# A change to a kernel

A Trainium2 kernel in Tile for eight cores. Each change is traced through the code before it is run; then its result is given, and at the end why.

## The inputs

From the reference program:

~~~python
D_MODEL = 1024
BATCH = 1
SEQ = 1024
DEPTH = 1
D_CONV = D_MODEL // 2
CONV_GROUPS = 8
CONV_WIDTH = 3
N_HEADS = 8
HEAD_DIM = 64
N_KV = 2
HPG = N_HEADS // N_KV
D_ATTN = N_HEADS * HEAD_DIM
D_MIX = D_CONV + D_ATTN
KV_DIM = N_KV * HEAD_DIM
CMP_LEN = 32
CMP_STRIDE = 16
CMP_HIDDEN = 2 * HEAD_DIM
SEL_LEN = 64
TOP_N = 16
WINDOW = 512
Q_BLOCK = 128
D_FF = -(-8 * D_MODEL // (3 * 256)) * 256
D_IN = 3 * D_CONV + D_ATTN + 6 * KV_DIM + 3 * N_HEADS
NEG = -1e30
FORCE = 1e9
kernel_name = "hybrid_conv_nsa_sandwich_adaln"
_drawn_inputs = setup_float32
def setup_float32(seed: int = 0) -> dict:
    key = jax.random.key(0)
    ks = jax.random.split(key, 24)
    f32 = jnp.float32
    L = DEPTH
    def nrm(k, shape, s):
        return jax.random.normal(k, shape, f32) * s
    def gain(k, shape):
        return 1.0 + 0.02 * jax.random.normal(k, shape, f32)
    return {
        "x": nrm(ks[0], (BATCH, SEQ, D_MODEL), 1.0),
        "c": nrm(ks[1], (BATCH, D_MODEL), 1.0),
        "w_mod": nrm(ks[2], (L, D_MODEL, 6 * D_MODEL), 0.5 * D_MODEL ** -0.5),
        "b_mod": nrm(ks[3], (L, 6 * D_MODEL), 0.01),
        "g_pre_mix": gain(ks[4], (L, D_MODEL)),
        "w_in": nrm(ks[5], (L, D_MODEL, D_IN), D_MODEL ** -0.5),
        "conv_w": nrm(ks[6], (L, CONV_WIDTH, D_CONV), CONV_WIDTH ** -0.5),
        "pos_cmp": nrm(ks[7], (L, CMP_LEN, HEAD_DIM), 0.1),
        "w_ck1": nrm(ks[8], (L, CMP_LEN, HEAD_DIM, CMP_HIDDEN), (CMP_LEN * HEAD_DIM) ** -0.5),
        "w_ck2": nrm(ks[9], (L, CMP_HIDDEN, HEAD_DIM), CMP_HIDDEN ** -0.5),
        "w_cv1": nrm(ks[10], (L, CMP_LEN, HEAD_DIM, CMP_HIDDEN), (CMP_LEN * HEAD_DIM) ** -0.5),
        "w_cv2": nrm(ks[11], (L, CMP_HIDDEN, HEAD_DIM), CMP_HIDDEN ** -0.5),
        "g_conv_out": gain(ks[12], (L, D_CONV)),
        "g_attn_out": gain(ks[13], (L, D_ATTN)),
        "w_out": nrm(ks[14], (L, D_MIX, D_MODEL), D_MIX ** -0.5),
        "g_post_mix": gain(ks[15], (L, D_MODEL)),
        "g_pre_ffn": gain(ks[16], (L, D_MODEL)),
        "w_gate": nrm(ks[17], (L, D_MODEL, D_FF), D_MODEL ** -0.5),
        "w_up": nrm(ks[18], (L, D_MODEL, D_FF), D_MODEL ** -0.5),
        "w_down": nrm(ks[19], (L, D_FF, D_MODEL), D_FF ** -0.5),
        "g_post_ffn": gain(ks[20], (L, D_MODEL)),
    }
def setup_float32(seed=0):
    import zlib
    import numpy as np
    out = dict(_drawn_inputs(seed))
    spreads = {}
    factors = {'b_mod': 3.569,
     'g_pre_mix': 6.708,
     'pos_cmp': 3.848,
     'g_conv_out': 28.447,
     'g_attn_out': 28.659,
     'g_post_mix': 8.0,
     'g_pre_ffn': 22.236,
     'g_post_ffn': 35.063}
    for name, (base, spread) in spreads.items():
        noise = np.random.default_rng([zlib.crc32(name.encode()), seed]).standard_normal(out[name].shape)
        drawn = base * np.exp(spread * noise) if base else spread * noise
        out[name] = __import__('jax').numpy.asarray(drawn.astype(out[name].dtype))
    for name, factor in factors.items():
        out[name] = (out[name] * factor).astype(out[name].dtype)
    return out
def setup_inputs():
    return {k: jnp.asarray(v).astype(jnp.bfloat16) for k, v in setup_float32(0).items()}
~~~

## The kernel

This version passes the check below. Parts that the changes do not touch are left out, as marked.

~~~python
from contextlib import ExitStack
import numpy as np
from concourse import mybir
import concourse.bass as bass
from concourse.libnrt import PhysicalAddress, logical_to_physical_core_id, get_dma_mask_from_physical
RG = [list(range(8))]
ALL = ("core_a", "core_b", "hbm")
NEGV = -1e30
F32 = mybir.dt.float32
BF = mybir.dt.bfloat16
FP = mybir.dt.float16
AF = mybir.ActivationFunctionType
OP = mybir.AluOpType
AX = mybir.AxisListType
# ... lines 15 to 25 left out
def _tables():
# ... lines 27 to 32 left out
    for h in range(8):
        sl = 2.0 ** -(h + 1)
# ... lines 35 to 50 left out
def _targets(arm):
    me = int(arm) % 128
    r = arm.logical % 8
    base = arm.logical - r
    def to(d):
        ph = logical_to_physical_core_id(base + d, 0)
        mask = 0xFFFF if d == r else get_dma_mask_from_physical(me, ph)
        return PhysicalAddress.from_phys(ph).pnc, mask
    def back(d):
        ph = logical_to_physical_core_id(base + d, 0)
        return 0xFFFF if d == r else get_dma_mask_from_physical(ph, me)
    return r, to, back
def kernel(tc, ins, outs):
    nc = tc.nc
    PE, ACT, DVE, POOL, SP = nc.tensor, nc.scalar, nc.vector, nc.gpsimd, nc.sync
    out = outs[0]
    aug_d = nc.inline_tensor(_tables())
    def after(i, *deps):
        for d in deps:
            tc.add_manual_dep(i.ins, d.ins.name,
                              mybir.DependencyInfo(mybir.DependencyClass.Sync, mybir.DependencyReason.DATA),
                              reason="pacing of the weight loads")
    with ExitStack() as st:
        wp = st.enter_context(tc.sbuf_pool(name="wp", bufs=1))
        ap = st.enter_context(tc.sbuf_pool(name="ap", bufs=1))
        wk = st.enter_context(tc.sbuf_pool(name="wk", bufs=2))
        pp = st.enter_context(tc.psum_pool(name="pp", bufs=3))
        po = st.enter_context(tc.psum_pool(name="po", bufs=1))
        st.enter_context(tc.manual_schedule())
        def ps(name, shape=(128, 512), dt=F32):
            return pp.tile(list(shape), dt, name=name, tag="ps")
        def ps2(name, tag):
            return po.tile([128, 8, 128], F32, name=name, tag=tag)
        def T(shape, dt, name, tag=None):
            return ap.tile(list(shape), dt, name=name, tag=tag or name)
        ACT.preload_act_table_set(LNEXP)
        cT = T([128, 1], BF, "cT")
        SP.dma_start(out=cT[:], in_=ins["c"][0, :].rearrange("(p o) -> p o", o=1))
        wm1 = wp.tile([128, 2048], BF, name="wm1", tag="wm1")
        SP.dma_start(out=wm1[:], in_=ins["w_mod"][0, :, 0:2048])
        xin = T([128, 1024], BF, "xin")
        SP.dma_start(out=xin[:], in_=ins["x"][0, :, :])
        vecr = T([100, 128], BF, "vecr")
        def vload(eng, nm, r0, n):
            eng.dma_start(out=vecr[r0:r0 + n, :], in_=ins[nm][0, :].rearrange("(r p) -> r p", p=128))
        vload(SP, "b_mod", 0, 48)
        vload(SP, "g_pre_mix", 48, 8)
        win_v = ins["w_in"][0].rearrange("(k p) n -> p k n", p=128)
        def wload(name, lo, hi, tag, gate=None):
            t = wp.tile([128, 8, hi - lo], BF, name=name, tag=tag)
            i = SP.dma_start(out=t[:], in_=win_v[:, :, lo:hi])
# ... lines 102 to 130 stand in the diff
            ACT.activation(dst, dst, AF.Exp, scale=-1.0)
            DVE.tensor_scalar(dst, dst, 1.0, None, OP.add)
            DVE.reciprocal(dst, dst)
        def rstd_of(ss, n, scale, name):
            r = wk.tile([128, n], F32, name="r_" + name)
            ACT.activation(r[:], ss, AF.Ln, scale=scale, bias=epsc[:])
            ACT.activation(r[:], r[:], AF.Exp, scale=-0.5)
            return r
        th = T([128, 1], F32, "th")
        sigmoid(th[:], cT[:])
        sT = T([128, 2], BF, "sT")
        DVE.tensor_tensor(th[:], th[:], cT[:], OP.mult)
        DVE.tensor_copy(sT[:, 0:1], th[:])
# ... lines 144 to 153 stand in the diff
            with tc.collective(replica_groups=RG, shared_outs=[sg[:]], sems=1) as cc:
                (s,) = cc.sems
                inc = cc.remote_dma_broadcast_einops(sg[:], sm[:], remote_sem=s, repeat="R p f -> S p R f")
                cc.wait_inc(s, inc, acquire=[sg[:]])
            return sg
        def mod_sum(sg, n, name):
# ... lines 160 to 190 stand in the diff
        A1 = T([128, 8], F32, "A1")
# ... lines 192 to 201 stand in the diff
        t4 = T([128, 8, 128], FP, "t4", "t4")
# ... lines 203 to 212 stand in the diff
        aff(cmq[:], zer8[:, :, 0:64], [[128, 8], [-16, 64]], -31, 1, OP.is_ge, NEGV)
        cmT = T([128, 8, 128], BF, "cmT", "cmT")
        aff(cmT[:], zer8[:], [[128, 8], [1, 128]], -31, -16, OP.is_ge, NEGV)
        POOL.memset(cmT[:, 0, 0:31], 0.0)
# ... lines 217 to 223 stand in the diff
        POOL.memset(vcs[:, 64:65], 1.0)
        hal = T([128, 9, 8], BF, "hal")
        POOL.memset(hal[:, 0, :], 0.0)
# ... lines 227 to 265 stand in the diff
        with tc.collective(replica_groups=RG, shared_outs=[recv[0:64], kcv[:], V[:]], sems=3) as cc:
            s1, s2, s3 = cc.sems
            i1 = cc.remote_dma_broadcast_einops(recv[0:64].rearrange("p a b c -> p a (b c)"),
                                                t1[:].rearrange("p a b c -> p a (b c)"), remote_sem=s1, rearrange=A2A)
            i2 = cc.remote_dma_broadcast_einops(kcv[:], t4[:], remote_sem=s2, rearrange=A2A)
            i3 = cc.remote_dma_broadcast_einops(V[:], t2[:], remote_sem=s3, rearrange=A2A)
# ... lines 272 to 281 stand in the diff
            dst = ps2(f"s1{b}", "s1a" if b == 1 else "s1b")
            if j not in nms:
                nms[j] = wk.tile([128, 3], FP, name="nm", bufs=5)
            first = None
            for c0 in range(0, n, 4):
                c1 = min(c0 + 4, n)
                mks = [(i, m_diag if lo + i == j else m_far) for i in range(c0, c1)
                       if lo + i == j or (b == 2 and lo + i == j - 4)]
                mm = PE.matmul(dst[:, c0:c1, :], qj, recv[:, lo + c0:lo + c1, b, :], start=True, stop=not mks)
# ... lines 291 to 356 stand in the diff
            ssy = wk.tile([128, 6], F32, name="ssy")
            eng.tensor_tensor(sq[:, 0:n, :], Yf[:, lo:hi, :], Yf[:, lo:hi, :], OP.mult)
            DVE.tensor_reduce(ssy[:, 0:n], sq[:, 0:n, :], AX.X, OP.add)
            r = rstd_of(ssy[:, 0:n], n, 1.0 / 64, f"a{n}")
            eng.tensor_tensor(ysend[:, lo:hi, :], Yf[:, lo:hi, :], r[:, :, None].broadcast_to([128, n, 64]), OP.mult)
        first_qk = p1_qk(7, 1)
        p1_qk(7, 2)
        cb = T([128, 2], F32, "cb")
        for b in (0, 1):
            pb = ps("pb")
            for l in range(32):
                PE.matmul(pb[:, 0:1], w1[64 * b:64 * b + 64, l, :], posT[64 * b:64 * b + 64, l:l + 1],
# ... lines 369 to 394 left out
        after(SP.dma_start(out=wm2[:], in_=ins["w_mod"][0, :, 2048:6144]), first_qk)
# ... lines 396 to 405 left out
        bs = T([128, 4, 128], BF, "bs")
        yc = T([128, 4, 128], F32, "yc")
        ysq = T([128, 4, 128], BF, "ysq")
        yT = T([128, 8, 128], BF, "yT")
        mh = T([128, 40], F32, "mh")
        def fill_mod():
# ... lines 412 to 415 left out
        def fill_c():
# ... lines 417 to 420 left out
        def fill_v():
            pvv = ps("pvv", (128, 4, 128))
            for i in range(4):
                proj(w_v, i * 128, pvv[:, i, :])
            DVE.tensor_tensor(z[:, :, 2:130], cs[:], pvv[:], OP.mult)
            DVE.tensor_copy(mh[:, 32:40].rearrange("p (a b) -> p a b", a=4), z[:, :, 128:130])
        def fill_b():
            pbb = ps("pbb", (128, 4, 128))
            for i in range(4):
                proj(w_b, i * 128, pbb[:, i, :])
            ACT.copy(bs[:], pbb[:])
# ... lines 432 to 493 stand in the diff
                for i in range(4):
                    dg = wk.tile([128, 128], BF, name="dg", bufs=4)
                    DVE.tensor_scalar(dg[:], ident, gc[:, hf * 4 + i:hf * 4 + i + 1], None, OP.mult)
                    PE.matmul(pg[:, i * 128:(i + 1) * 128], ones[:], dg[:], start=True, stop=True)
                ACT.copy(g[:, hf * 512:(hf + 1) * 512], pg[:])
            return g
        pym = ps2("pym", "s1a")
        pymv = [pym[:, 0:4, :].rearrange("p a b -> p (a b)"), pym[:, 4:8, :].rearrange("p a b -> p (a b)")]
# ... lines 502 to 516 stand in the diff
        FG = [(0, 4), (4, 4), (8, 3)]
        gv = ins["w_gate"][0].rearrange("(k p) n -> p k n", p=128)
        uv = ins["w_up"][0].rearrange("(k p) n -> p k n", p=128)
        dv = ins["w_down"][0].rearrange("(t p) d -> p t d", p=128)
        w_g, w_u, w_d = [], [], []
        def load_gu(i, gate=None):
            f0, n = FG[i]
            tg = wp.tile([128, 8, n * 128], BF, name=f"wg{i}", tag=f"wg{i}")
            tu = wp.tile([128, 8, n * 128], BF, name=f"wu{i}", tag=f"wu{i}")
            d = SP.dma_start(out=tg[:], in_=gv[:, :, f0 * 128:(f0 + n) * 128])
            if gate is not None:
                after(d, gate)
            SP.dma_start(out=tu[:], in_=uv[:, :, f0 * 128:(f0 + n) * 128])
# ... lines 530 to 539 stand in the diff
                DVE.tensor_tensor(t[:, sl], pys[hf], g[:, sl], OP.mult)
            s1_ = wk.tile([128, 1], F32, name="ss1")
            DVE.tensor_tensor(s1_[:], ss[:, 0:1], ss[:, 1:2], OP.add)
            r = rstd_of(s1_[:], 1, 1.0 / 1024, "p")
# ... lines 544 to 572 stand in the diff
            n = len(ts)
            for w, p in ((w_g, pg), (w_u, pu)):
                for x, t in enumerate(ts):
                    wt, i = w[t // 4], t % 4
                    if t < 2:
# ... lines 578 to 598 stand in the diff
                    td = wp.tile([128, n, 1024], BF, name=f"wd{f0}", tag=tag)
                    SP.dma_start(out=td[:], in_=dv[:, f0:f0 + n, :])
                    for i in range(n):
# ... lines 602 to 650 stand in the diff
~~~

## The check

Each version is built for the chip and then run in the instruction-level simulator with its race detector on. The run must end, and the outputs must be finite and agree with the reference within bounds. A version can fail by a data race, a semaphore race, a deadlock, NaN or inf, wrong values, a read of memory that it has not written, or a refusal by the build. The simulator fills memory that was never written with NaN and refuses most reads of bytes that still belong to an earlier tile. Tile gives a tile its slot at its first write; tiles of one tag take their slots in the order in which the code first writes them, while other ready work may be reordered; a deadlock over slots is found when the kernel is built. The race detector takes semaphore waits and drains, with what follows from them, as order. Queue order serves between TensorE's matmuls and transposes, except in the row-tile case below; on another engine it does not order a compute instruction's write after an earlier compute instruction's read, whatever the distance. It also counts as data races, when nothing orders them, two engines on one PSUM bank and 32-partition quadrant, reads included; two matmuls from different row tiles of one tiling mode into one bank and quadrant; and two Pool instructions in which different Q7 cores both read or both write the same 16 partitions, the cores being counted from each operand's start partition. A wait on an engine's compute instruction covers its earlier compute instructions. Most reads of SBUF or PSUM bytes last written under another tensor's name are refused, padding included.

## Change 1, to the kernel above

~~~diff
--- before.py
+++ after.py
@@ -102,29 +102,21 @@
             if gate is not None:
                 after(i, gate)
             return t
-        w_q = wload("w_q", 1536, 2048, "wA")
-        vload(SP, "g_pre_ffn", 56, 8)
-        vload(SP, "g_post_mix", 64, 8)
-        vload(SP, "g_post_ffn", 72, 8)
-        vload(SP, "g_conv_out", 80, 4)
-        SP.dma_start(out=vecr[84:96, :], in_=ins["conv_w"][0].rearrange("w (r p) -> (w r) p", p=128))
-        vload(SP, "g_attn_out", 96, 4)
         posr = T([32, 2, 64], BF, "posr")
-        SP.dma_start(out=posr[:], in_=ins["pos_cmp"][0][:, None, :].broadcast_to([32, 2, 64]))
         ones = T([128, 128], BF, "ones")
         DVE.memset(ones[:], 1.0)
         epsc = T([128, 1], F32, "epsc")
         DVE.memset(epsc[:], EPS)
         onef = T([128, 1], F32, "onef")
         DVE.memset(onef[:], 1.0)
-        zer = T([128, 128], BF, "zer")
+        zer = T([128, 512], BF, "zer")
         DVE.memset(zer[:], 0.0)
         identb = T([128, 128], BF, "identb")
         ident = identb[:]
         identf = T([128, 128], FP, "identf")
         def aff(dst, src, pattern, base, cm, op, fill):
             POOL.affine_select(dst, src, pattern, op, fill, base=base, channel_multiplier=cm)
-        aff(ident, zer[:], [[-1, 128]], 0, 1, OP.not_equal, 1.0)
+        aff(ident, zer[:, 0:128], [[-1, 128]], 0, 1, OP.not_equal, 1.0)
         DVE.tensor_copy(identf[:], ident)
         def sigmoid(dst, src, scale=1.0):
             DVE.tensor_scalar(dst, src, scale, -80.0, OP.mult, OP.max)
@@ -144,10 +136,11 @@
         DVE.tensor_tensor(sT[:, 1:2], th[:], sT[:, 0:1], OP.subtract)
         def mod_mm(w, n, name):
             p = ps("p" + name)
-            for i in range(n):
-                PE.matmul(p[:, 2 * i:2 * i + 2], w[:, i * 128:(i + 1) * 128], sT[:], start=True, stop=True)
+            for x in range(n):
+                mm = PE.matmul(p[:, 2 * x:2 * x + 2], w[:, x * 128:(x + 1) * 128], sT[:], start=True, stop=True)
+                i = i if x else mm
             sm = T([128, n], F32, "sm" + name)
-            i = DVE.tensor_reduce(sm[:], p[:, 0:2 * n].rearrange("p (n t) -> p n t", t=2), AX.X, OP.add)
+            DVE.tensor_reduce(sm[:], p[:, 0:2 * n].rearrange("p (n t) -> p n t", t=2), AX.X, OP.add)
             return sm, i
         def mod_gather(sm, n, name):
             sg = T([128, 8, n], F32, "sg" + name)
@@ -160,31 +153,55 @@
             mo = T([128, n], F32, "mo" + name)
             DVE.tensor_reduce(mo[:], sg[:].rearrange("p r f -> p f r"), AX.X, OP.add)
             return mo
-        sm1, sm1i = mod_mm(wm1, 16, "m1")
+        def warm(n):
+            p = ps("warm")
+            for i in range(n):
+                PE.matmul(p[:], zer[:, 0:128], zer[:], start=True, stop=True)
+        sm1, mm1i = mod_mm(wm1, 16, "m1")
+        w_q = wload("w_q", 1536, 2048, "wA", gate=mm1i)
         sg1 = mod_gather(sm1, 16, "m1")
-        w_kv = wload("w_kv", 2048, 2840, "wE", gate=sm1i)
+        w_kv = wload("w_kv", 2048, 2840, "wE")
         pid = SP.partition_id()
-        recv = T([71, 8, 3, 128], FP, "recv")
+        recv = T([128, 8, 3, 128], FP, "recv")
+        DVE.memset(recv[64:128], 0.0)
         SP.dma_start(out=recv[64:71].rearrange("p a b c -> p (a b c)"),
                      in_=aug_d[bass.ds(pid, 1), :, 0:3072].rearrange("a p f -> (a p) f"))
-        kc = T([71, 128], FP, "kc")
+        kc = T([128, 128], FP, "kc")
+        DVE.memset(kc[:], 0.0)
         SP.dma_start(out=kc[64:71, :], in_=aug_d[bass.ds(pid, 1), :, 3072:3200].rearrange("a p f -> (a p) f"))
+        w1 = wp.tile([128, 32, 128], BF, name="w1", tag="w1")
+        SP.dma_start(out=w1[0:64], in_=ins["w_ck1"][0].rearrange("l d h -> d l h"))
+        SP.dma_start(out=w1[64:128], in_=ins["w_cv1"][0].rearrange("l d h -> d l h"))
+        vecr2 = T([44, 128], BF, "vecr2")
+        def vload2(nm, r0, n):
+            SP.dma_start(out=vecr2[r0:r0 + n, :], in_=ins[nm][0, :].rearrange("(r p) -> r p", p=128))
+        SP.dma_start(out=posr[:], in_=ins["pos_cmp"][0][:, None, :].broadcast_to([32, 2, 64]))
+        vload2("g_pre_ffn", 0, 8)
+        vload2("g_post_mix", 8, 8)
+        vload2("g_post_ffn", 16, 8)
+        vload2("g_conv_out", 24, 4)
+        SP.dma_start(out=vecr2[28:40, :], in_=ins["conv_w"][0].rearrange("w (r p) -> (w r) p", p=128))
+        vload2("g_attn_out", 40, 4)
+        w2 = T([128, 2, 64], BF, "w2")
+        SP.dma_start(out=w2[:, 0, :], in_=ins["w_ck2"][0])
+        SP.dma_start(out=w2[:, 1, :], in_=ins["w_cv2"][0])
         junk = T([128, 1024], BF, "junk")
         ss0 = T([128, 1], F32, "ss0")
         ACT.activation(junk[:], xin[:], AF.Square, accum_out=ss0[:])
         rx = rstd_of(ss0[:], 1, 1.0 / 1024, "x")
         xn = T([128, 1024], FP, "xn")
         DVE.tensor_scalar(xn[:], xin[:], rx[:], None, OP.mult)
-        ptx = ps("ptx", (128, 8, 128), FP)
-        for i in range(8):
-            PE.transpose(ptx[:, i, :], xn[:, i * 128:(i + 1) * 128], identf[:])
+        def transpose8(src):
+            pts = [ps("ptx", (128, 8, 128), FP), ps("ptx", (128, 8, 128), FP)]
+            for i in range(8):
+                PE.transpose(pts[i // 4][:, i % 4, :], src[:, i * 128:(i + 1) * 128], identf[:])
+            return pts
+        ptx = transpose8(xn)
+        warm(8)
         pv = ps("pv", (128, 1024), BF)
-        PE.transpose(pv[:, 0:100], vecr[:], ident[0:100, 0:100])
-        PE.transpose(pv[:, 128:160], posr[:].rearrange("p a b -> p (a b)"), ident[0:32, 0:32])
-        vec = T([128, 100], F32, "vec")
-        DVE.tensor_copy(vec[:], pv[:, 0:100])
-        posT = T([128, 32], BF, "posT")
-        DVE.tensor_copy(posT[:], pv[:, 128:160])
+        PE.transpose(pv[:, 0:56], vecr[0:56, :], ident[0:56, 0:56])
+        vec = T([128, 56], F32, "vec")
+        DVE.tensor_copy(vec[:], pv[:, 0:56])
         mo1 = mod_sum(sg1, 16, "m1")
         mc1 = T([128, 16], F32, "mc1")
         DVE.tensor_tensor(mc1[:], mo1[:], vec[:, 0:16], OP.add)
@@ -192,10 +209,10 @@
         DVE.scalar_tensor_tensor(A1[:], mc1[:, 8:16], 1.0, vec[:, 48:56], OP.add, OP.mult)
         def evac_T(dst, pt, A, B):
             for i in range(8):
-                if i % 2 == 0:
-                    DVE.tensor_scalar(dst[:, i, :], pt[:, i, :], A[:, i:i + 1], B[:, i:i + 1], OP.mult, OP.add)
+                if i < 4:
+                    DVE.tensor_scalar(dst[:, i, :], pt[0][:, i, :], A[:, i:i + 1], B[:, i:i + 1], OP.mult, OP.add)
                 else:
-                    ACT.activation(dst[:, i, :], pt[:, i, :], AF.Identity, scale=A[:, i:i + 1], bias=B[:, i:i + 1])
+                    ACT.activation(dst[:, i, :], pt[1][:, i - 4, :], AF.Identity, scale=A[:, i:i + 1], bias=B[:, i:i + 1])
         hT = T([128, 8, 128], FP, "hT")
         evac_T(hT, ptx, A1, mc1[:, 0:8])
         t1 = T([64, 8, 3, 128], FP, "t1", "t1")
@@ -203,10 +220,10 @@
         t2 = T([128, 8, 133], BF, "t2")
         masks = T([128, 4, 128], BF, "masks")
         m_diag, m_far, mT_diag, mT_far = [masks[:, i, :] for i in range(4)]
-        aff(m_diag, zer[:], [[-1, 128]], 0, 1, OP.is_ge, NEGV)
-        aff(m_far, zer[:], [[1, 128]], 0, -1, OP.is_gt, NEGV)
-        aff(mT_diag, zer[:], [[1, 128]], 0, -1, OP.is_ge, NEGV)
-        aff(mT_far, zer[:], [[-1, 128]], 0, 1, OP.is_gt, NEGV)
+        aff(m_diag, zer[:, 0:128], [[-1, 128]], 0, 1, OP.is_ge, NEGV)
+        aff(m_far, zer[:, 0:128], [[1, 128]], 0, -1, OP.is_gt, NEGV)
+        aff(mT_diag, zer[:, 0:128], [[1, 128]], 0, -1, OP.is_ge, NEGV)
+        aff(mT_far, zer[:, 0:128], [[-1, 128]], 0, 1, OP.is_gt, NEGV)
         cmq = T([128, 8, 64], BF, "cmq", "cmq")
         zer8 = T([128, 8, 128], BF, "zer8", "x2")
         POOL.memset(zer8[:], 0.0)
@@ -217,7 +234,6 @@
         anyv = T([128, 1], F32, "anyv")
         aff(anyv[:], onef[:], [[1, 1]], -31, 1, OP.is_ge, 0.0)
         aff(cmq[:, 0, :], cmq[:, 0, :], [[0, 64]], -31, 1, OP.is_ge, 0.0)
-        POOL.memset(kc[0:64, :], 0.0)
         POOL.memset(t2[:, :, 64:65], 1.0)
         POOL.memset(t2[:, :, 129:130], 1.0)
         vcs = T([64, 65], BF, "vcs")
@@ -227,39 +243,44 @@
         def proj(w, c0, dst):
             for k in range(8):
                 PE.matmul(dst, w[:, k, c0:c0 + 128], hT[:, k, :], start=(k == 0), stop=(k == 7))
-        pq = ps("pq", (128, 4, 128))
+        pq = ps2("pq", "s1a")
         for i in range(4):
-            proj(w_q, i * 128, pq[:, i, :])
-            ACT.mul(t1[:, 2 * i, 0, :], pq[0:64, i, :], 0.125)
-            DVE.tensor_scalar(t1[:, 2 * i + 1, 0, :], pq[64:128, i, :], 0.125, None, OP.mult)
+            proj(w_q, i * 128, pq[:, 2 * i - i % 2, :])
+            if i % 2:
+                for half in (0, 1):
+                    src, dst = pq[64 * half:64 * half + 64, 4 * (i // 2):4 * (i // 2) + 2, :], t1[:, 2 * i - 2 + half:2 * i + 2:2, 0, :]
+                    if i == 1:
+                        ACT.mul(dst, src, 0.125)
+                    else:
+                        DVE.tensor_scalar(dst, src, 0.125, None, OP.mult)
         def rep(src):
             return src[:, None, :].broadcast_to([64, 4, 128])
-        pk = ps("pk", (128, 4, 128))
-        for b, c0 in ((0, 256), (1, 512)):
-            proj(w_kv, c0, pk[:, b, :])
-            DVE.tensor_copy(t1[:, 0:4, b + 1, :], rep(pk[0:64, b, :]))
-            ACT.copy(t1[:, 4:8, b + 1, :], rep(pk[64:128, b, :]))
-        pk2 = ps("pk2", (128, 4, 128))
-        for b, c0 in ((0, 0), (1, 128)):
-            proj(w_kv, c0, pk2[:, b, :])
-            DVE.tensor_copy(t4[64 * b:64 * b + 64, 0:4, :], rep(pk2[0:64, b, :]))
-            ACT.copy(t4[64 * b:64 * b + 64, 4:8, :], rep(pk2[64:128, b, :]))
-        pvs = ps("pvs", (128, 2, 152))
+        warm(6)
+        pk = ps2("pk", "s1b")
+        for b, c0, eng in ((0, 256, DVE.tensor_copy), (1, 512, ACT.copy)):
+            p = pk[:, 4 * b, :]
+            proj(w_kv, c0, p)
+            eng(t1[:, 0:4, b + 1, :], rep(p[0:64]))
+            eng(t1[:, 4:8, b + 1, :], rep(p[64:128]))
+        for b, c0, eng in ((0, 0, DVE.tensor_copy), (1, 128, ACT.copy)):
+            p = ps("pk2")[:, 0:128]
+            proj(w_kv, c0, p)
+            eng(t4[64 * b:64 * b + 64, 0:4, :], rep(p[0:64]))
+            eng(t4[64 * b:64 * b + 64, 4:8, :], rep(p[64:128]))
+        pvs = [ps("pvs"), ps("pvw")]
         for b, c0, n in ((1, 640, 152), (0, 384, 128)):
             for k in range(8):
-                PE.matmul(pvs[:, b, 0:n], hT[:, k, :], w_kv[:, k, c0:c0 + n], start=(k == 0), stop=(k == 7))
+                PE.matmul(pvs[b][:, 0:n], hT[:, k, :], w_kv[:, k, c0:c0 + n], start=(k == 0), stop=(k == 7))
         gth = T([128, 24], F32, "gth")
-        sigmoid(gth[:], pvs[:, 1, 128:152])
+        sigmoid(gth[:], pvs[1][:, 128:152])
+        warm(4)
+        pv2 = ps("pv2", (128, 1024), BF)
+        PE.transpose(pv2[:, 0:32], posr[:].rearrange("p a b -> p (a b)"), ident[0:32, 0:32])
+        PE.transpose(pv2[:, 32:76], vecr2[:], ident[0:44, 0:44])
         for b, eng in ((1, ACT.copy), (0, DVE.tensor_copy)):
             eng(t2[:, :, 65 * b:65 * b + 64].rearrange("p (g n) f -> p g n f", g=2),
-                pvs[:, b, 0:128].rearrange("p (g f) -> p g f", g=2)[:, :, None, :].broadcast_to([128, 2, 4, 64]))
-        t2i = DVE.tensor_copy(t2[:, :, 130:133], gth[:].rearrange("p (h c) -> p h c", c=3))
-        w1 = wp.tile([128, 32, 128], BF, name="w1", tag="w1")
-        after(SP.dma_start(out=w1[0:64], in_=ins["w_ck1"][0].rearrange("l d h -> d l h")), t2i)
-        SP.dma_start(out=w1[64:128], in_=ins["w_cv1"][0].rearrange("l d h -> d l h"))
-        w2 = T([128, 2, 64], BF, "w2")
-        SP.dma_start(out=w2[:, 0, :], in_=ins["w_ck2"][0])
-        SP.dma_start(out=w2[:, 1, :], in_=ins["w_cv2"][0])
+                pvs[b][:, 0:128].rearrange("p (g f) -> p g f", g=2)[:, :, None, :].broadcast_to([128, 2, 4, 64]))
+        DVE.tensor_copy(t2[:, :, 130:133], gth[:].rearrange("p (h c) -> p h c", c=3))
         kcv = T([128, 8, 128], FP, "kcv", "kcv")
         V = T([128, 8, 133], BF, "V")
         A2A = "R p S f -> S p R f"
@@ -272,10 +293,17 @@
             cc.wait_inc(s1, i1, acquire=[recv[0:64]])
             cc.wait_inc(s2, i2, acquire=[kcv[:]])
             cc.wait_inc(s3, i3, acquire=[V[:]])
-        nms = {}
+        posT = T([128, 32], BF, "posT")
+        DVE.tensor_copy(posT[:], pv2[:, 0:32])
+        vc2 = T([128, 44], F32, "vc2")
+        DVE.tensor_copy(vc2[:], pv2[:, 32:76])
+        cdiag = T([128, 12, 128], BF, "cdiag")
+        for i in range(12):
+            POOL.tensor_scalar(cdiag[:, i, :], ident, vc2[:, 28 + i:29 + i], None, OP.mult)
+        nms, S1 = {}, {}
         def lo_of(b, j):
             return 0 if b == 1 else max(0, j - 4)
-        def p1_qk(j, b):
+        def p1_qk(j, b, with_c=False):
             qj = recv[:, j, 0, :]
             lo = lo_of(b, j)
             n = j + 1 - lo
@@ -291,66 +319,71 @@
                 first = first or mm
                 for x, (i, mk) in enumerate(mks):
                     PE.matmul(dst[:, i, :], ident, mk, start=False, stop=(x == len(mks) - 1))
+            if b == 2:
+                S1[j] = dst
+            red_c = p1_c(j) if with_c else None
             DVE.tensor_reduce(nms[j][:, b:b + 1], dst[:, 0:n, :].rearrange("p a b -> p (a b)"), AX.X, OP.max, negate=True)
+            if red_c:
+                red_c()
             return first
-        def p1_c(j):
+        def p1_c(j, own_bank=False):
             qj = recv[:, j, 0, :]
-            pc_ = ps("s1c")
+            pc_ = ps("s1c")[:, 0:128] if own_bank else S1[j][:, 5, :]
             PE.matmul(pc_[:, 0:63], qj, kc[:, 0:63], start=True, stop=False)
             PE.matmul(pc_[:, 0:63], ident, cmq[:, j, 0:63], start=False, stop=True)
-            DVE.tensor_reduce(nms[j][:, 0:1], pc_[:, 0:63], AX.X, OP.max, negate=True)
+            return lambda: DVE.tensor_reduce(nms[j][:, 0:1], pc_[:, 0:63], AX.X, OP.max, negate=True)
         def put_m(j):
             pn = ps("pn", (128, 1024), FP)
             PE.transpose(pn[0:3, 0:128], nms[j][:], identf[:])
             DVE.tensor_copy(recv[64:67, j, 0, :], pn[0:3, 0:128])
         Yf = T([128, 8, 64], F32, "Yf")
         ysend = T([128, 8, 64], BF, "ysend")
-        def p2(j, extra):
+        units = []
+        for j in range(7, -1, -1):
+            tiles = [(0, 0)] + [(b, i) for b in (1, 2) for i in range(lo_of(b, j), j + 1)]
+            units += [(j, x, tiles[x:x + 4], x + 4 >= len(tiles)) for x in range(0, len(tiles), 4)]
+        es, os_ = {}, {}
+        def score(g):
+            j, _, u, _ = units[g]
             qj = recv[:, j, 0, :]
-            o = po.tile([128, 3, 65], F32, name="o", tag="o")
-            tiles = [(0, 0)] + [(b, i) for b in (1, 2) for i in range(lo_of(b, j), j + 1)]
-            units = [tiles[x:x + 4] for x in range(0, len(tiles), 4)]
-            es = []
-            def score(u):
-                p = ps("s2", (128, 4, 128))
-                e = wk.tile([128, 4, 128], BF, name="e", bufs=5)
-                for x, (b, i) in enumerate(u):
-                    if b == 0:
-                        lhsT, mk = kc[:], cmT[:, j, :]
-                    else:
-                        lhsT = recv[:, i, b, :]
-                        mk = mT_diag if i == j else (mT_far if b == 2 and i == j - 4 else None)
-                    PE.matmul(p[:, x, :], lhsT, qj, start=True, stop=(mk is None))
-                    if mk is not None:
-                        PE.matmul(p[:, x, :], ident, mk, start=False, stop=True)
-                ACT.activation(e[:, 0:len(u), :], p[:, 0:len(u), :], AF.Exp)
-                es.append(e)
-            def sums(n):
-                for x, (b, i) in enumerate(units[n]):
-                    if b == 0:
-                        PE.matmul(o[:, 0, :], es[n][0:63, x, :], vcs[0:63, :], start=True, stop=True)
-                    else:
-                        PE.matmul(o[:, b, :], es[n][:, x, :], V[:, i, 65 * b - 65:65 * b], start=(i == lo_of(b, j)),
-                                  stop=(i == j))
-            score(units[0])
-            for n in range(len(units)):
-                if n + 1 < len(units):
-                    score(units[n + 1])
-                for f in extra[n:n + 1] if n < len(units) - 1 else extra[n:]:
-                    f()
-                sums(n)
+            p = ps("s2", (128, 4, 128))
+            e = wk.tile([128, 4, 128], BF, name="e", bufs=4)
+            for x, (b, i) in enumerate(u):
+                if b == 0:
+                    lhsT, mk = kc[:], cmT[:, j, :]
+                else:
+                    lhsT = recv[:, i, b, :]
+                    mk = mT_diag if i == j else (mT_far if b == 2 and i == j - 4 else None)
+                PE.matmul(p[:, x, :], lhsT, qj, start=True, stop=(mk is None))
+                if mk is not None:
+                    PE.matmul(p[:, x, :], ident, mk, start=False, stop=True)
+            ACT.activation(e[:, 0:len(u), :], p[:, 0:len(u), :], AF.Exp)
+            es[g] = e
+        def sums(g):
+            j, x0, u, last = units[g]
+            if x0 == 0:
+                os_[j] = po.tile([128, 3, 65], F32, name="o", tag="o")
+            o = os_[j]
+            for x, (b, i) in enumerate(u):
+                if b == 0:
+                    PE.matmul(o[:, 0, :], es[g][0:63, x, :], vcs[0:63, :], start=True, stop=True)
+                else:
+                    PE.matmul(o[:, b, :], es[g][:, x, :], V[:, i, 65 * b - 65:65 * b], start=(i == lo_of(b, j)),
+                              stop=(i == j))
+            if last:
+                osb = wk.tile([128, 3, 65], F32, name="osb")
+                ACT.copy(osb[:], o[:])
+                combine(j, osb, DVE if j == 0 else POOL)
+        def combine(j, osb, eng):
             co = wk.tile([128, 3], F32, name="co")
-            DVE.reciprocal(co[:], o[:, :, 64])
-            osb = wk.tile([128, 3, 64], F32, name="osb")
-            ACT.copy(osb[:], o[:, :, 0:64])
-            return co, osb
-        def combine(j, co, osb, eng):
+            DVE.reciprocal(co[:], osb[:, :, 64])
             eng.tensor_tensor(co[:], co[:], V[:, j, 130:133], OP.mult)
             if j == 0:
                 eng.tensor_tensor(co[:, 0:1], co[:, 0:1], anyv[:], OP.mult)
-            eng.tensor_tensor(osb[:], osb[:], co[:, :, None].broadcast_to([128, 3, 64]), OP.mult)
-            eng.tensor_tensor(osb[:, 0, :], osb[:, 0, :], osb[:, 1, :], OP.add)
-            eng.tensor_tensor(Yf[:, j, :], osb[:, 0, :], osb[:, 2, :], OP.add)
+            ow = osb[:, :, 0:64]
+            eng.tensor_tensor(ow, ow, co[:, :, None].broadcast_to([128, 3, 64]), OP.mult)
+            eng.tensor_tensor(osb[:, 0, 0:64], osb[:, 0, 0:64], osb[:, 1, 0:64], OP.add)
+            eng.tensor_tensor(Yf[:, j, :], osb[:, 0, 0:64], osb[:, 2, 0:64], OP.add)
         def ynorm(lo, hi, eng):
             n = hi - lo
             sq = wk.tile([128, 6, 64], F32, name="sq")
@@ -432,62 +465,64 @@
         mg = T([128, 9, 40], F32, "mg")
         POOL.memset(mg[:, 0, :], 0.0)
         pidp = POOL.partition_id()
+        pidv = DVE.partition_id()
         def gather_mh():
             with tc.collective(replica_groups=RG, shared_outs=[mg[:, 1:9, :]], sems=1) as cc:
                 (s,) = cc.sems
                 inc = cc.remote_dma_broadcast_einops(mg[:, 1:9, :], mh[:], remote_sem=s, repeat="R p f -> S p R f")
                 cc.wait_inc(s, inc, acquire=[mg[:, 1:9, :]])
-        def cw(v0):
-            return vec[:, v0:v0 + 4][:, :, None].broadcast_to([128, 4, 128])
-        tmp = T([128, 4, 128], F32, "ctmp")
-        def conv_taps():
             POOL.tensor_copy(z[:, :, 0:2], mg[:, bass.ds(pidp, 1), 32:40].rearrange("p o (a b) -> p (o a) b", a=4))
-            POOL.tensor_tensor(yc[:], z[:, :, 0:128], cw(84), OP.mult)
-            POOL.tensor_tensor(tmp[:], z[:, :, 1:129], cw(88), OP.mult)
-            POOL.tensor_tensor(yc[:], yc[:], tmp[:], OP.add)
-            POOL.tensor_tensor(tmp[:], z[:, :, 2:130], cw(92), OP.mult)
-            POOL.tensor_tensor(yc[:], yc[:], tmp[:], OP.add)
-        p1_c(7)
-        p1_c(6)
+        p1_c(7, True)()
+        p1_c(6, True)()
         put_m(7)
-        fills = {5: fill_mod, 4: fill_c, 3: fill_v}
-        for j in range(7, -1, -1):
-            extra = []
-            if j >= 2:
-                extra = [lambda j=j: p1_qk(j - 2, 1), lambda j=j: p1_qk(j - 2, 2), lambda j=j: p1_c(j - 2)]
-            if j >= 1:
-                extra.append(lambda j=j: put_m(j - 1))
-            if j in fills:
-                extra.append(fills[j])
-            co, osb = p2(j, extra)
-            combine(j, co, osb, DVE if j == 0 else POOL)
-            if j == 2:
-                gather_mh()
+        put_m(6)
+        work = {5: [fill_mod], 4: [fill_c], 3: [fill_v]}
+        todo = []
+        LAG = 2
+        for g in range(len(units) + LAG):
+            if g < len(units):
+                j, x0, _, _ = units[g]
+                if x0 == 0:
+                    if j >= 2:
+                        todo += [lambda j=j: p1_qk(j - 2, 1), lambda j=j: p1_qk(j - 2, 2, True)]
+                    if j <= 5:
+                        put_m(j)
+                    todo += work.get(j, [])
+                score(g)
+            if todo:
+                todo.pop(0)()
+            if g >= LAG:
+                sums(g - LAG)
+                if units[g - LAG][0] == 2 and units[g - LAG][3]:
+                    gather_mh()
         fill_b()
         ynorm(2, 8, POOL)
         ynorm(0, 2, DVE)
-        yr = T([128, 8, 64], BF, "yr")
+        yr = T([128, 8, 64], BF, "yr", "cmq")
         with tc.collective(replica_groups=RG, shared_outs=[yr[:]], sems=1) as cc:
             (s,) = cc.sems
             inc = cc.remote_dma_broadcast_einops(yr[:], ysend[:], remote_sem=s, rearrange=A2A)
-            conv_taps()
             cc.wait_inc(s, inc, acquire=[yr[:]])
-        DVE.tensor_tensor(yc[:], yc[:], bs[:], OP.mult)
-        DVE.tensor_tensor(ysq[:], yc[:], yc[:], OP.mult)
+        pz = ps("pz", (128, 4, 128))
+        for i in range(4):
+            for w in range(3):
+                PE.matmul(pz[:, i, :], cdiag[:, 4 * w + i, :], z[:, i, w:w + 128], start=(w == 0), stop=(w == 2))
+        DVE.tensor_tensor(yc[:], pz[:], bs[:], OP.mult)
+        ACT.activation(ysq[:], yc[:], AF.Square)
         pcs = ps("pcs")
         for i in range(4):
             PE.matmul(pcs[:, 0:128], ones[:], ysq[:, i, :], start=(i == 0), stop=(i == 3))
         rc = rstd_of(pcs[:, 0:128], 128, 1.0 / 512, "c")
         for i in range(4):
-            DVE.scalar_tensor_tensor(yT[:, i, :], yc[:, i, :], vec[:, 80 + i:81 + i], rc[:], OP.mult, OP.mult)
+            DVE.scalar_tensor_tensor(yT[:, i, :], yc[:, i, :], vc2[:, 24 + i:25 + i], rc[:], OP.mult, OP.mult)
         mc2 = T([128, 32], F32, "mc2")
         DVE.tensor_reduce(mc2[:], mg[:, 1:9, 0:32].rearrange("p r f -> p f r"), AX.X, OP.add)
         DVE.tensor_tensor(mc2[:], mc2[:], vec[:, 16:48], OP.add)
         A2 = T([128, 8], F32, "A2")
-        DVE.scalar_tensor_tensor(A2[:], mc2[:, 16:24], 1.0, vec[:, 56:64], OP.add, OP.mult)
+        DVE.scalar_tensor_tensor(A2[:], mc2[:, 16:24], 1.0, vc2[:, 0:8], OP.add, OP.mult)
         def bcast_g(n, m0, v0):
             gc = T([128, 8], F32, f"gc{n}")
-            DVE.tensor_tensor(gc[:], mc2[:, m0:m0 + 8], vec[:, v0:v0 + 8], OP.mult)
+            DVE.tensor_tensor(gc[:], mc2[:, m0:m0 + 8], vc2[:, v0:v0 + 8], OP.mult)
             g = T([128, 1024], BF, f"G{n}", ("G0", "cmT")[n])
             for hf in (0, 1):
                 pg = ps("pg")
@@ -502,15 +537,17 @@
         for k in range(4):
             for hf in (0, 1):
                 PE.matmul(pymv[hf], yT[:, k, :], w_o[0][:, k, hf * 512:(hf + 1) * 512], start=(k == 0), stop=False)
+        G0 = bcast_g(0, 0, 8)
+        G1 = bcast_g(1, 24, 16)
         pa = ps("pa", (128, 8, 128), BF)
         yrf = yr[:].rearrange("p h d -> p (h d)")
         for i in range(4):
             first_y = PE.transpose(pa[:, i, :], yrf[:, i * 128:(i + 1) * 128], ident)
         for i in range(4):
             if i % 2:
-                ACT.activation(yT[:, 4 + i, :], pa[:, i, :], AF.Identity, scale=vec[:, 96 + i:97 + i])
+                ACT.activation(yT[:, 4 + i, :], pa[:, i, :], AF.Identity, scale=vc2[:, 40 + i:41 + i])
             else:
-                DVE.tensor_scalar(yT[:, 4 + i, :], pa[:, i, :], vec[:, 96 + i:97 + i], None, OP.mult)
+                DVE.tensor_scalar(yT[:, 4 + i, :], pa[:, i, :], vc2[:, 40 + i:41 + i], None, OP.mult)
         for hf in (0, 1):
             for k in range(4):
                 PE.matmul(pymv[hf], yT[:, 4 + k, :], w_o[1][:, k, hf * 512:(hf + 1) * 512], start=False, stop=(k == 3))
@@ -530,10 +567,9 @@
             w_g.append(tg)
             w_u.append(tu)
         load_gu(0, first_y)
-        G0 = bcast_g(0, 0, 64)
-        def post(pys, g, base, dst):
+        def post(pys, g, base, dst, ss_next=None):
             ss = wk.tile([128, 2], F32, name="ss2")
-            t = T([128, 1024], F32, "pt")
+            t = T([128, 1024], F32, "pt", "pt")
             for hf in (0, 1):
                 sl = slice(hf * 512, (hf + 1) * 512)
                 ACT.activation(junk[:, sl], pys[hf], AF.Square, accum_out=ss[:, hf:hf + 1])
@@ -544,29 +580,38 @@
             for hf in (0, 1):
                 sl = slice(hf * 512, (hf + 1) * 512)
                 DVE.scalar_tensor_tensor(dst[:, sl], t[:, sl], r[:], base[:, sl], OP.mult, OP.add)
+                if ss_next is not None:
+                    ACT.activation(junk[:, sl], dst[:, sl], AF.Square, accum_out=ss_next[:, hf:hf + 1])
         x1 = T([128, 1024], F32, "x1")
-        post(pymv, G0, xin, x1)
-        ss3 = T([128, 1], F32, "ss3")
-        ACT.activation(junk[:], x1[:], AF.Square, accum_out=ss3[:])
-        rx2 = rstd_of(ss3[:], 1, 1.0 / 1024, "x")
-        DVE.tensor_scalar(xn[:], x1[:], rx2[:], None, OP.mult)
-        pt2 = ps("ptx", (128, 8, 128), FP)
-        for i in range(8):
-            PE.transpose(pt2[:, i, :], xn[:, i * 128:(i + 1) * 128], identf[:])
+        ss3 = T([128, 2], F32, "ss3")
+        post(pymv, G0, xin, x1, ss3)
+        warm(8)
+        ss4 = T([128, 1], F32, "ss4")
+        DVE.tensor_tensor(ss4[:], ss3[:, 0:1], ss3[:, 1:2], OP.add)
+        rx2 = rstd_of(ss4[:], 1, 1.0 / 1024, "x")
+        DVE.tensor_scalar(xn[:, 0:512], x1[:, 0:512], rx2[:], None, OP.mult)
+        ACT.mul(xn[:, 512:1024], x1[:, 512:1024], rx2[:])
+        pt2 = transpose8(xn)
         h2 = T([128, 2, 8, 128], FP, "h2", "recv")
         evac_T(h2[:, 0], pt2, A2, mc2[:, 8:16])
+        def pair_arms():
+            for arm in tc.SwitchCoreId([mybir.EngineType.Pool], n=128):
+                r, to, back = _targets(arm)
+                yield arm, r, to, back
         with tc.collective(replica_groups=RG, shared_outs=[h2[:, 1]], sems=1, stream="h2") as cc:
             (s,) = cc.sems
-            for arm in tc.SwitchCoreId([mybir.EngineType.Pool], n=128):
-                r, to, back = _targets(arm)
+            for arm, r, to, back in pair_arms():
                 pnc, mask = to(r ^ 1)
                 cc.remote_dma_fused([bass.RemoteDMATransfer(
                     dma_engine_mask=mask, src=bass.Src(h2[:, 0]),
                     dst=bass.Dst(h2[:, 1], rid=arm.pa.rid, pnc=pnc, write_sem=s.sem))])
                 cc.wait_inc(s, bin(back(r ^ 1)).count("1"), acquire=[h2[:, 1]])
         ACT.preload_act_table_set("silu_and_others")
+        warm(6)
         fT = T([128, 11, 2, 128], BF, "fT", "t1")
+        par = pidv % 2
         ffirst = []
+        ogs = []
         def ffn_tiles(ts):
             pg = ps("fg", (128, 2, 2, 128))
             pu = ps("fu", (128, 2, 2, 128))
@@ -578,21 +623,27 @@
                         for b in (0, 1):
                             for k in range(8):
                                 mm = PE.matmul(p[:, x, b, :], wt[:, k, i * 128:(i + 1) * 128], h2[:, b, k, :],
-                                          start=(k == 0), stop=(k == 7))
+                                               start=(k == 0), stop=(k == 7))
                                 if b == 1:
                                     ffirst.append(mm)
                     else:
                         for k in range(8):
                             PE.matmul(p[:, x, :, :], wt[:, k, i * 128:(i + 1) * 128], h2[:, :, k, :],
                                       start=(k == 0), stop=(k == 7))
-            sg = wk.tile([128, 2, 256], F32, name="sg")
-            ACT.activation(sg[:, 0:n, :], pg[:, 0:n].rearrange("p a b c -> p a (b c)"), AF.Silu)
-            DVE.tensor_tensor(fT[:, ts[0]:ts[0] + n].rearrange("p a b c -> p a (b c)"), sg[:, 0:n, :],
-                              pu[:, 0:n].rearrange("p a b c -> p a (b c)"), OP.mult)
+            sg = wk.tile([128, 2, 2, 128], F32, name="sg")
+            ACT.activation(sg[:, 0:n], pg[:, 0:n], AF.Silu)
+            t0 = ts[0]
+            for b in (0, 1):
+                slot = par if b == 0 else 1 - par
+                DVE.tensor_tensor(fT[:, t0:t0 + n, bass.ds(slot, 1), :].rearrange("p t o q -> p t (o q)"),
+                                  sg[:, 0:n, b, :], pu[:, 0:n, b, :], OP.mult)
         for t in range(0, 10, 2):
             ffn_tiles([t, t + 1])
+            if t in (2, 4):
+                og = wp.tile([128, 4, 1024], BF, name=f"og{t}", tag=("wA", "wB")[t // 4])
+                DVE.memset(og[:], 0.0)
+                ogs.append(og)
             if t == 0:
-                G1 = bcast_g(1, 24, 72)
                 load_gu(1, ffirst[0])
                 load_gu(2)
                 for (f0, n), tag in zip(FG, ("wC", "wD", "w1")):
@@ -602,49 +653,67 @@
                         w_d.append(td[:, i, :])
         ffn_tiles([10])
         ACT.preload_act_table_set(LNEXP)
-        fsend = T([128, 1024], BF, "fsend", "kcv")
-        frecv = T([128, 1024], BF, "frecv", "t4")
-        pdo = ps2("pdo", "s1a")
-        pdm = ps2("pdm", "s1b")
-        def halves(p):
-            return [p[:, 0:4, :].rearrange("p a b -> p (a b)"), p[:, 4:8, :].rearrange("p a b -> p (a b)")]
-        pdov, pdmv = halves(pdo), halves(pdm)
-        for hf in (0, 1):
-            for t in range(11):
-                PE.matmul(pdov[hf], fT[:, t, 1, :], w_d[t][:, hf * 512:(hf + 1) * 512], start=(t == 0), stop=(t == 10))
-            (ACT.copy if hf else DVE.tensor_copy)(fsend[:, hf * 512:(hf + 1) * 512], pdov[hf])
-        with tc.collective(replica_groups=RG, shared_outs=[frecv[:]], sems=1, stream="fr") as cc:
-            (s,) = cc.sems
-            for arm in tc.SwitchCoreId([mybir.EngineType.Pool], n=128):
-                r, to, back = _targets(arm)
-                pnc, mask = to(r ^ 1)
-                cc.remote_dma_fused([bass.RemoteDMATransfer(
-                    dma_engine_mask=mask, src=bass.Src(fsend[:]),
-                    dst=bass.Dst(frecv[:], rid=arm.pa.rid, pnc=pnc, write_sem=s.sem))])
-                cc.wait_inc(s, bin(back(r ^ 1)).count("1"), acquire=[frecv[:]])
-        for hf in (0, 1):
-            for t in range(11):
-                PE.matmul(pdmv[hf], fT[:, t, 0, :], w_d[t][:, hf * 512:(hf + 1) * 512], start=(t == 0), stop=False)
-            PE.matmul(pdmv[hf], ident, frecv[:, hf * 512:(hf + 1) * 512], start=False, stop=True)
-        x2 = T([128, 1024], BF, "x2", "x2")
-        post(pdmv, G1, x1, x2)
         ov = out[0].rearrange("(r p) f -> p r f", p=128)
-        ogs = []
-        for hf, tag in enumerate(("wA", "wB")):
-            og = wp.tile([128, 8, 512], BF, name=f"og{hf}", tag=tag)
-            POOL.memset(og[:], 0.0)
-            ogs.append(og)
-        with tc.collective(replica_groups=RG, shared_outs=[og[:] for og in ogs], sems=2, stream="og") as cc:
-            for arm in tc.SwitchCoreId([mybir.EngineType.Pool], n=128):
-                r, to, back = _targets(arm)
-                pnc, mask = to(0)
+        x2 = []
+        pend = []
+        def down(b):
+            pd = ps2(f"pd{b}", "s1a" if b == 0 else "s1b")
+            pdv = [pd[:, 0:4, :].rearrange("p a b -> p (a b)"), pd[:, 4:8, :].rearrange("p a b -> p (a b)")]
+            fs = T([128, 1024], BF, f"fsend{b}", ("kcv", "xn")[b])
+            fr = T([128, 1024], BF, f"frecv{b}", ("t4", "t2")[b])
+            if b == 0:
+                DVE.memset(fr[:], 0.0)
+            else:
+                POOL.memset(fr[:], 0.0)
+            for hf in (0, 1):
+                sl = slice(hf * 512, (hf + 1) * 512)
+                for t in range(11):
+                    PE.matmul(pdv[hf], fT[:, t, b, :], w_d[t][:, sl], start=(t == 0), stop=(t == 10))
+                if hf == 0:
+                    for f in pend:
+                        f()
+                    pend.clear()
+                (ACT.copy if hf else DVE.tensor_copy)(fs[:, sl], pdv[hf])
+            with tc.collective(replica_groups=RG, shared_outs=[fr[:]], sems=1, stream=f"fr{b}") as cc:
+                (s,) = cc.sems
+                for arm, r, to, back in pair_arms():
+                    if r % 2 != b:
+                        pnc, mask = to(r ^ 1)
+                        cc.remote_dma_fused([bass.RemoteDMATransfer(
+                            dma_engine_mask=mask, src=bass.Src(fs[:]),
+                            dst=bass.Dst(fr[:], rid=arm.pa.rid, pnc=pnc, write_sem=s.sem))])
+                    else:
+                        cc.wait_entry_barrier(synchronizes=[])
+                        cc.wait_inc(s, bin(back(r ^ 1)).count("1"), acquire=[fr[:]])
+            def finish():
                 for hf in (0, 1):
-                    cc.remote_dma_fused([bass.RemoteDMATransfer(
-                        dma_engine_mask=mask, src=bass.Src(x2[:, hf * 512:(hf + 1) * 512]),
-                        dst=bass.Dst(ogs[hf][:, r, :], rid=arm.pa.rid, pnc=pnc, write_sem=cc.sems[hf].sem))])
-                if r == 0:
-                    for hf in (0, 1):
-                        cc.wait_inc(cc.sems[hf], sum(bin(back(d)).count("1") for d in range(8)), acquire=[ogs[hf][:]])
-        for hf in (0, 1):
-            for i, eng in ((0, SP), (1, ACT)):
-                eng.dma_start(out=ov[:, 4 * i:4 * i + 4, hf * 512:(hf + 1) * 512], in_=ogs[hf][:, 4 * i:4 * i + 4, :])
+                    sl = slice(hf * 512, (hf + 1) * 512)
+                    PE.matmul(pdv[hf], ident, fs[:, sl], start=True, stop=False)
+                    PE.matmul(pdv[hf], ident, fr[:, sl], start=False, stop=True)
+                xo = T([128, 1024], BF, f"xo{b}", ("x2", "yc")[b])
+                post(pdv, G1, x1, xo)
+                og = ogs[b]
+                with tc.collective(replica_groups=RG, shared_outs=[og[:]], sems=2, stream=f"og{b}") as cc:
+                    for arm, r, to, back in pair_arms():
+                        if r % 2 == b:
+                            pnc, mask = to(0)
+                            for hf in (0, 1):
+                                sl = slice(hf * 512, (hf + 1) * 512)
+                                cc.remote_dma_fused([bass.RemoteDMATransfer(
+                                    dma_engine_mask=mask, src=bass.Src(xo[:, sl]),
+                                    dst=bass.Dst(og[:, r // 2, sl], rid=arm.pa.rid, pnc=pnc, write_sem=cc.sems[hf].sem))])
+                        else:
+                            cc.wait_entry_barrier(synchronizes=[])
+                        if r == 0:
+                            for hf in (0, 1):
+                                cc.wait_inc(cc.sems[hf], sum(bin(back(d)).count("1") for d in range(b, 8, 2)),
+                                            acquire=[og[:, :, hf * 512:(hf + 1) * 512]])
+                for hf in (0, 1):
+                    for i, eng in ((0, SP), (1, ACT)):
+                        eng.dma_start(out=ov[:, 4 * i + b:4 * i + b + 3:2, hf * 512:(hf + 1) * 512],
+                                      in_=og[:, 2 * i:2 * i + 2, hf * 512:(hf + 1) * 512])
+            pend.append(finish)
+        down(0)
+        down(1)
+        for f in pend:
+            f()
~~~

### Trace

1. Hunks in order.
 - Loads: `w_q` and the later vectors move down. `zer` grows to 512 columns.
 - `mod_mm`: returns its first matmul.
 - Front: `warm`; `recv`/`kc` go to 128 partitions; `w1`, `vecr2`, `w2` load early; `transpose8` uses two banks.
 - Evacuation: `evac_T` is split by bank. `aff` sources are sliced; the `kc` memset goes.
 - Projections: `pq`/`pk` go to `s1a`/`s1b`; `pvs` takes two tiles; `pv2` is new.
 - Scores: `posT`, `vc2`, `cdiag`; `p1_c` inside `S1[j]`; flat `units` with LAG 2.
 - Middle: conv on PE, `yr` on tag `cmq`, G0 and G1 early.
 - Tail: `post` with `ss_next`; `fT` in parity slots; `og` early; `down(0)`, `down(1)`.

2. `i = i if x else mm`: at x=0 the conditional takes `mm`, so `i` is bound before it is read. The gate on `w_q` waits for one matmul that needs only `wm1` and `sT`, both loaded or computed independently of `w_q`. No cycle.

3. `recv = T([128, 8, 3, 128])`: who writes rows 71–127? `DVE.memset(recv[64:128], 0.0)` does, then the aug DMA writes 64–70, and the collective writes 0–63. `kc` is wholly memset, then DMA'd at 64–70; its rows 0–63 were zeroed by Pool before. Rows 71–127 multiply zero by zero, so K=128 gives the K=71 result.

4. `ps` has three slots. First writes run pm1, ptx0, ptx1, warm, pv. Both ptx tiles live until `evac_T`, which needs `A1`, which needs `vec`, which needs pv. Can pv get a slot? pm1 is freed by its reduce, so warm takes that slot. Warm's last accessor is its own matmul, ahead of pv, so that slot is free for pv without touching ptx. It is tight, and it would be a cycle only if slots rotated blindly; a slot comes from whichever tiles have been released. The same form recurs with pvs[1], pvs[0], warm, pv2: pv2 follows warm.

5. PSUM space: `ps` 3 banks, `s1a` 2, `s1b` 2, `o` 1, which is 8. `ptx` is 8×128×2 = 2 KiB, one bank each.

6. `pq[:, 2 * i - i % 2, :]`: i=0,1,2,3 gives 0,1,4,5. At i=1, half 0 copies 0:2 to `t1[:, 0:4:2]`, heads 0 and 2; half 1 to 1 and 3. At i=3 it is 4:6 to heads 4,6 and 5,7. This matches the old 2i and 2i+1. ACT reads bank 0 while PE fills bank 1. `pk` uses indices 0 and 4, again separate banks.

7. `vecr2` rows: pre_ffn 0, post_mix 8, post_ffn 16, conv_out 24, conv_w 28–39, attn_out 40. Readers: `vc2[:, 0:8]`, `bcast_g(0, 0, 8)`, `bcast_g(1, 24, 16)`, `24 + i`, `28 + i`, `40 + i`. All agree. `pv2` columns 32:76 give 44. The transposes of 2-byte elements have counts 32, 44 and 56, all even, so the paired writes land whole.

8. `pc_ = S1[j][:, 5, :]`: does it overlap the b=2 scores? n is at most 5, so indices 0–4. Index 4 shares the bank with 5, and `start=True` at 5 clears bits there. On PE the MATMULs complete in order and index 4's group has stopped, so no later accumulation is spoiled; the Trainium skill's PSUM page says the clear touches bits, not data. The reduces come after both.

9. Units: j=7..0 have 14,13,12,11,9,7,5,3 tiles, so 4,4,3,3,3,2,2,1 units, 22 in all. Starts are 0,4,8,11,14,17,19,21. todo: g0 and g1 do p1_qk(5); g4, g5 do 4; g8, g9 do 3 and g10 `fill_mod`; g11, g12 do 2 and g13 `fill_c`; g14, g15 do 1 and g16 `fill_v`; g17, g18 do 0. `put_m(5)` is at g8, `put_m(1)` at g19, `put_m(0)` at g21, each after its scores. `gather_mh` comes at g=20, since unit 18 is j=2's last, after both fills of `mh`. The list is empty at the end.

10. `e` has 4 buffers. At g the live tiles are g-2, g-1, g, three. `o` has one: the next j's first matmul waits for `ACT.copy(osb[:], o[:])`, issued at the previous last unit. Groups b=0, 1, 2 in `o`'s bank run one after another. `osb` now carries column 64, read by the reciprocal before the in-place products of columns 0–63.

11. Conv: `cdiag[:, 4 * w + i, :]` against `z[:, i, w:w + 128]`; rows of conv_w are `(w r)`, r of 4, so the index is right. The halo is written in `gather_mh`. The dtype of `z` is in left-out lines; with float32 there the matmul operands would mix. The printed lines do not show it.

12. Tags: `yr` 1024 bytes on `cmq` 1024; `xo1` 2048 on `yc` 2048; `fsend1` on `xn` 2048; `frecv1` 2048 on `t2` 2128. Old readers (p1_c, conv scaling, transposes, the first exchange) all precede. `fr` and `og` are memset under their own names, so cores without a remote write read zeros.

13. `fT` slot: own block goes to `par`, the partner's to `1 - par`, so both slots are filled on every core. `down(b)` then handles the owner of parity b: cores with `r % 2 != b` send, the others wait for `back(r ^ 1)`. `finish` adds `fs` and `fr`. On non-owners the result is finite and unused. `start=True` over `pdv` follows the `fs` copies, which read those banks, a tracked hazard.

14. Output: `og[:, r // 2, sl]`, waits over `range(b, 8, 2)`, four senders. Store `ov[:, 4 * i + b:4 * i + b + 3:2]` takes blocks 4i+b and 4i+b+2, slots 2i and 2i+1. Right.

15. Could `finish` inside `down(1)` hang? Core 0's ACT waits at the `og0` store before copying half 1 of `fs1`. `og0` needs even cores' `finish`, which need `fr0`, sent by the odd cores in `down(0)`. Pool order is fr0, fr1 memset, og0, fr1 everywhere. Non-senders call `wait_entry_barrier`; how the builder treats the empty list is not printed. No cycle shows.

16. DVE operands: `tensor_tensor` with `pz` or `pu` has one PSUM input, as the Trainium skill's PSUM page demands. Two-input SBUF ops start at partition 0. Pool touches only SBUF.

17. Space: added `cdiag` 3072, `zer` 768, `vecr2` 256 and small tiles; removed `ctmp` 2048, one `e` 1024, `yr` 1024. Growth is about nil.

18. Nothing followed to a failure. The riskiest access is the remote write into `fr` and `og` over reused slots, closed by the memset before the collective and `cc.wait_inc(s, bin(back(r ^ 1)).count("1"), acquire=[fr[:]])`. Residual doubt lies in the slot supply at `pv`, the unseen `z` dtype and the barrier arms. The forecast is a pass.

Verdict before the run: it passes the check (chance of passing: 73 in 100).

### Result

The version passed the check.

## Why change 1 passed

A near version read memory that it had not written, or went out of bounds:

~~~text
concourse.bass_interp.WorkerFailure: Worker process crashed during simulation: 2 (exit code 1), 4 (exit code 1), 5 (exit code 1), 6 (exit code 1), 8 (exit code 1)
Worker 2 raised RuntimeError: Attempt to read data for sbuf tensor og0_2180 (id: 183) accessed memory that's potentially conflicting with
- w_q_165 (line 100, id: 20)
(The other workers' errors are in this exception's `raised`, and on stderr.)
~~~

From that version to this one:

~~~diff
--- before.py
+++ after.py
@@ -612,4 +612,5 @@
         par = pidv % 2
         ffirst = []
+        ogs = []
         def ffn_tiles(ts):
             pg = ps("fg", (128, 2, 2, 128))
@@ -639,4 +640,8 @@
         for t in range(0, 10, 2):
             ffn_tiles([t, t + 1])
+            if t in (2, 4):
+                og = wp.tile([128, 4, 1024], BF, name=f"og{t}", tag=("wA", "wB")[t // 4])
+                DVE.memset(og[:], 0.0)
+                ogs.append(og)
             if t == 0:
                 load_gu(1, ffirst[0])
@@ -688,5 +693,5 @@
                 xo = T([128, 1024], BF, f"xo{b}", ("x2", "yc")[b])
                 post(pdv, G1, x1, xo)
-                og = wp.tile([128, 4, 1024], BF, name=f"og{b}", tag=("wA", "wB")[b])
+                og = ogs[b]
                 with tc.collective(replica_groups=RG, shared_outs=[og[:]], sems=2, stream=f"og{b}") as cc:
                     for arm, r, to, back in pair_arms():
~~~

The easiest break is in `og`. Each arm with `r % 2 == b` sends with `to(0)`, so only core 0 receives rows: four senders fill its four `og[:, r // 2, sl]` slots. Yet every core runs `eng.dma_start(out=ov[...], in_=og[...])` outside the arms, and on the seven others nothing remote ever lands there. What keeps the read legal is `DVE.memset(og[:], 0.0)`. It writes the whole tile under its own name, after `w_q` in slot `wA` is finished with, and the collective and stores follow it.

The near version took `og` inside `finish` with tag `wA` or `wB` and wrote nothing locally. Worker 2 then read `og0`, whose bytes were last written as `w_q`, and the simulator refused. The message names the tiles, not the instruction, but the output stores are the only reads of `og` in the code. The three differing places (`ogs = []`, the creation with memset, `og = ogs[b]`) add that write and move the tile ahead of `finish`. The deciding rule, that most reads of bytes last written under another tensor's name are refused, comes from the check's text and the message. The kernel before the change had the same protection, `POOL.memset(og[:], 0.0)`.

On a chip. No chip run of this version is shown, and a pass in the simulator leaves that open.

The trace in hindsight. Steps 12 and 18 decided it: both name the memset, and step 12 says that `fr` and `og` are written "under their own names", so cores without a remote write read zeros. The near version's run shows that without that write the read of `og` is refused. What a missing `fr` memset would do is not run.

Recounted and correct: 22 units with starts 0, 4, 8, 11, 14, 17, 19, 21; 44 rows in `vecr2`; 4096 bytes added against 4096 removed in step 17; four senders per `og`.

Step 11 left the dtype of `z` open and step 15 the arms with `wait_entry_barrier`; step 9's "both fills of `mh`" rests on the left-out body of `fill_mod`. The pass settles these in the simulator. That `wait_inc` itself holds no engine also supports step 15's lack of a cycle.

To carry over. When a collective delivers into a tile on one core only but all cores read that tile afterwards, check that each core writes the whole tile locally under its own name first, above all where its slot held another tile.
